# A change to a kernel

A Trainium2 kernel in Tile for eight cores. Each change is traced through the code before it is run; then its result is given, and at the end why.

## The inputs

From the reference program:

~~~python
D_MODEL = 2048
BATCH = 1
SEQ = 512
DEPTH = 1
HEAD_DIM = 128
CONV_WIDTH = D_MODEL // 2
CONV_GROUPS = CONV_WIDTH // HEAD_DIM
DIL_PAIRS = ((128, 1), (512, 4), (2048, 16))
N_DIL = len(DIL_PAIRS)
HEADS_PER_DIL = (D_MODEL // 2) // HEAD_DIM
N_PAT_HEADS = N_DIL * HEADS_PER_DIL
ATTN_OUT_WIDTH = HEADS_PER_DIL * HEAD_DIM
MIX_WIDTH = CONV_WIDTH + ATTN_OUT_WIDTH
QKV_WIDTH = N_PAT_HEADS * HEAD_DIM
PROJ_WIDTH = 3 * CONV_WIDTH + 3 * QKV_WIDTH
SPLITS = [CONV_WIDTH, 2 * CONV_WIDTH, 3 * CONV_WIDTH,
          3 * CONV_WIDTH + QKV_WIDTH, 3 * CONV_WIDTH + 2 * QKV_WIDTH]
D_FF = 256 * (-(-(8 * D_MODEL) // (3 * 256)))
N_BUCKETS = 32
MAX_DISTANCE = 2048
BLK = 128
LN_EPS = 1e-5
ALPHA = (2 * DEPTH) ** 0.25
BETA = (8 * DEPTH) ** -0.25
kernel_name = "hybrid_conv_dilated_attn_deepnorm_layer"
_drawn_inputs = setup_float32
def setup_float32(seed: int = 0) -> dict:
    key = jax.random.key(0)
    ks = jax.random.split(key, 13)
    f32 = jnp.float32
    col_scale = jnp.concatenate([
        jnp.full((CONV_WIDTH,), BETA, f32),
        jnp.ones((2 * CONV_WIDTH + 2 * QKV_WIDTH,), f32),
        jnp.full((QKV_WIDTH,), BETA, f32)])
    return {
        "x": jax.random.normal(ks[0], (BATCH, SEQ, D_MODEL), f32),
        "w_in": jax.random.normal(ks[1], (DEPTH, D_MODEL, PROJ_WIDTH), f32) * (D_MODEL ** -0.5) * col_scale,
        "conv_mix_w": jax.random.normal(ks[2], (DEPTH, 3, CONV_WIDTH), f32) * (3 ** -0.5),
        "w_out": jax.random.normal(ks[3], (DEPTH, MIX_WIDTH, D_MODEL), f32) * (MIX_WIDTH ** -0.5) * BETA,
        "ln1_g": 1.0 + 0.02 * jax.random.normal(ks[4], (DEPTH, D_MODEL), f32),
        "ln1_b": 0.02 * jax.random.normal(ks[5], (DEPTH, D_MODEL), f32),
        "w_up": jax.random.normal(ks[6], (DEPTH, D_MODEL, 2 * D_FF), f32) * (D_MODEL ** -0.5) * BETA,
        "ffn_conv_w": jax.random.normal(ks[7], (DEPTH, 3, 2 * D_FF), f32) * (3 ** -0.5),
        "ffn_conv_b": 0.02 * jax.random.normal(ks[8], (DEPTH, 2 * D_FF), f32),
        "w_down": jax.random.normal(ks[9], (DEPTH, D_FF, D_MODEL), f32) * (D_FF ** -0.5) * BETA,
        "ln2_g": 1.0 + 0.02 * jax.random.normal(ks[10], (DEPTH, D_MODEL), f32),
        "ln2_b": 0.02 * jax.random.normal(ks[11], (DEPTH, D_MODEL), f32),
        "rel_bias": 0.2 * jax.random.normal(ks[12], (N_BUCKETS, N_PAT_HEADS), f32),
    }
def setup_float32(seed=0):
    import zlib
    import numpy as np
    out = dict(_drawn_inputs(seed))
    spreads = {}
    factors = {'ln1_g': 7.775,
     'ln1_b': 7.433,
     'ffn_conv_b': 8.0,
     'ln2_g': 8.202,
     'ln2_b': 8.328,
     'rel_bias': 8.0}
    for name, (base, spread) in spreads.items():
        noise = np.random.default_rng([zlib.crc32(name.encode()), seed]).standard_normal(out[name].shape)
        drawn = base * np.exp(spread * noise) if base else spread * noise
        out[name] = __import__('jax').numpy.asarray(drawn.astype(out[name].dtype))
    for name, factor in factors.items():
        out[name] = (out[name] * factor).astype(out[name].dtype)
    return out
def setup_inputs():
    return {k: jnp.asarray(v).astype(jnp.bfloat16) for k, v in setup_float32(0).items()}
~~~

## The kernel

This version passes the check below. Lines that stand in the diff are not repeated here, as marked.

~~~python
import math
import ml_dtypes
import numpy as np
import concourse.bass as bass
from concourse import mybir
ALL = [list(range(8))]
BF = mybir.dt.bfloat16
F32 = mybir.dt.float32
ALU = mybir.AluOpType
ACT = mybir.ActivationFunctionType
AX = mybir.AxisListType
D = 2048
S = 512
HALF = 256
HD = 128
DILS = (1, 4, 16)
DFF = 5632
FC = DFF // 8
KT = D // 128
ALPHA = 2.0 ** 0.25
SCALE = HD ** -0.5
EPS = 1e-5
NEG = -1e30
def input_shard_spec():
    return {}
def _bucket(dist):
    n = np.maximum(dist, 1).astype(np.float32)
    large = 16 + (np.log(n / 16) / math.log(2048 / 16) * 16).astype(np.int32)
    large = np.minimum(large, 31)
    return np.where(dist < 16, dist, large).astype(np.int32)
def _onehot():
    m = np.zeros((33, 3, 640), np.float32)
    dist = 511 - np.arange(640)
    for g, dil in enumerate(DILS):
        ok = (dist >= 0) & (dist % dil == 0) & (dist // dil <= 128)
        b = _bucket(np.clip(dist, 0, None))
        for j in range(640):
            m[b[j] if ok[j] else 32, g, j] = 1.0
    return m.astype(ml_dtypes.bfloat16)
# ... lines 40 to 118 stand in the diff
                base = part * DFF
                nc.sync.dma_start(
                    cwr[11 * t + r0:11 * t + r0 + 5, :],
                    s_[bass.ds(pid * FC + base, 640)].rearrange("(i c) -> i c", c=128),
                )
                nc.sync.dma_start(
# ... lines 125 to 142 stand in the diff
                dst = xT[:, kk * 8:kk * 8 + 8, t * 128:(t + 1) * 128]
                if kk == 0:
# ... lines 145 to 190 stand in the diff
                nc.tensor.matmul(
# ... lines 192 to 217 stand in the diff
                spans.append((g, k0, off))
                off += 128 * (n + 1 - k0)
            W = off
            s_sb = T([128, 1280], F32, O_S, f"s_sb{n}")
            for g, k0, o in spans:
                w = 128 * (n + 1 - k0)
                ps = psum("s")
                nc.tensor.matmul(
                    ps[:, 0:w], qk[2 * g][:, n * 128:(n + 1) * 128], qk[2 * g + 1][:, k0 * 128:(n + 1) * 128],
                    start=True, stop=True,
                )
                nc.vector.tensor_tensor(s_sb[:, o:o + w], ps[:, 0:w], strips[:, g, 512 - w:512], ALU.add)
            st = sp.tile([128, 4], F32, tag="attst", bufs=2, name="attst")
            nc.vector.reduce_max(st[:, 0:1], s_sb[:, 0:W], axis=AX.X, negate=True)
            P = T([128, 1280], BF, O_S + 5120 + 2560 * (n % 2), f"P{n}")
# ... lines 233 to 248 stand in the diff
                    py[:], V[:, kb, g * 128:(g + 1) * 128], PT[:, i * 128:(i + 1) * 128],
                    start=i == 0, stop=i == len(blocks) - 1,
# ... lines 251 to 362 stand in the diff
            for tap in (1, 0):
                nc.vector.scalar_tensor_tensor(
# ... lines 365 to 400 stand in the diff
~~~

## The check

Each version is built for the chip and then run in the instruction-level simulator with its race detector on. The run must end, and the outputs must be finite and agree with the reference within bounds. A version can fail by a data race, a semaphore race, a deadlock, NaN or inf, wrong values, a read of memory that it has not written, or a refusal by the build. The simulator fills memory that was never written with NaN and refuses most reads of bytes that still belong to an earlier tile. Tile gives a tile its slot at its first write; tiles of one tag take their slots in the order in which the code first writes them, while other ready work may be reordered; a deadlock over slots is found when the kernel is built.

## Change 1, to the kernel above

~~~diff
--- before.py
+++ after.py
@@ -40,79 +40,92 @@
 def kernel(tc, ins, outs):
     nc = tc.nc
     out = outs[0]
+    x, w_in, w_up = ins["x"], ins["w_in"], ins["w_up"]
     pid = nc.sync.partition_id()
-    x = ins["x"]
-    w_in = ins["w_in"]
-    w_up = ins["w_up"]
+    ET = mybir.EngineType
+    SYNC = mybir.DependencyInfo(mybir.DependencyClass.Sync, mybir.DependencyReason.DATA)
+    def after(later, earlier):
+        tc.add_manual_dep(later.ins, earlier.ins.name, SYNC, reason="paces the weight loads")
+    bf16 = ml_dtypes.bfloat16
     onehot_d = nc.inline_tensor(_onehot(), name="onehot_c")
-    ident_d = nc.inline_tensor(np.eye(128).astype(ml_dtypes.bfloat16), name="ident_c")
-    flip_d = nc.inline_tensor(np.eye(128)[::-1].copy().astype(ml_dtypes.bfloat16), name="flip_c")
+    ident_d = nc.inline_tensor(np.eye(128).astype(bf16), name="ident_c")
+    flip_d = nc.inline_tensor(np.eye(128)[::-1].copy().astype(bf16), name="flip_c")
     p = np.arange(128)
-    blk = ((p[:, None] // 4) == (p[None, :] // 4)).astype(np.float32) / D
+    blk = ((p[:, None] // 8) == (p[None, :] // 8)).astype(np.float32) / D
     blk_d = nc.inline_tensor(blk, name="blk_c")
-    sel = np.zeros((16, 4, 128), np.float32)
+    sel = np.zeros((32, 4, 128), np.float32)
     for i in range(4):
-        for c in range(4):
-            sel[4 * i + c, i, c::4] = 1.0
-    sel_d = nc.inline_tensor(sel.astype(ml_dtypes.bfloat16), name="sel_c")
+        for c in range(8):
+            sel[8 * i + c, i, c::8] = 1.0
+    sel_d = nc.inline_tensor(sel.astype(bf16), name="sel_c")
     scr = nc.dram_tensor("bias_scr", [3, 640], BF)
+    O_WIN, O_XT, O_WUP, O_HT, O_R1, O_WOUT = 0, 49152, 65536, 110592, 126976, 143360
+    O_STRIP = O_WOUT + 8192
+    O_QK = O_STRIP + 3072
+    O_V = O_QK + 6144
+    O_CV = O_V + 3072
+    O_Y = O_CV + 5152
+    O_S = O_Y + 2048
+    O_PART = O_S + 5120 + 2 * 2560 + 2560
+    O_MISC = O_PART + 2 * 4096
+    O_FF = O_QK
+    O_UB = O_WOUT
+    MAIN = O_MISC
     with (
         tc.sbuf_pool(name="main", bufs=1) as mp,
         tc.sbuf_pool(name="small", bufs=1) as sp,
         tc.psum_pool(name="ps", bufs=1) as pp,
+        tc.manual_schedule(engines={ET.PE, ET.DVE, ET.Activation, ET.Pool, ET.SP}),
     ):
         def T(shape, dt, off, name):
             return mp.tile(shape, dt, name=name, offset=off)
         def psum(tag, shape=(128, 512), dt=F32):
             n = {"mm": 3, "s": 2, "pt": 1, "y": 1, "misc": 1}[tag]
             return pp.tile(list(shape), dt, tag=tag, bufs=n, name="ps_" + tag)
-        O_WIN, O_XT, O_WUP, O_HT, O_R1, O_WOUT = 0, 49152, 65536, 110592, 126976, 135168
-        O_STRIP, O_QK, O_V, O_CV, O_Y, O_S = 143360, 146432, 152576, 155648, 160800, 162848
-        O_PART, O_GB, O_XR, O_H1, O_Z = 175648, 179744, 183840, 185888, 187936
-        O_UB = O_WOUT
-        O_FF = 146496
-        xs = []
-        for t in range(4):
-            xt_ = T([128, D], BF, O_WUP + 4096 * t, f"xs{t}")
-            nc.sync.dma_start(xt_[:], x[0, t * 128:(t + 1) * 128, :])
-            xs.append(xt_)
-        ident = sp.tile([128, 128], BF, name="ident")
-        nc.scalar.dma_start(ident[:], ident_d[:, :])
-        flip = sp.tile([128, 128], BF, name="flip")
-        nc.scalar.dma_start(flip[:], flip_d[:, :])
         def wload(tile, base):
-            nc.sync.dma_start(
+            return nc.sync.dma_start(
                 tile,
                 w_in[0, :, bass.ds(pid * 128 + base, 128)].rearrange("(k p) c -> p k c", p=128),
             )
+        xs = [T([128, D], BF, O_WUP + 4096 * t, f"xs{t}") for t in range(4)]
         wq = [T([128, KT, 128], BF, O_WIN + 4096 * i, f"wq{i}") for i in range(6)]
         wv = T([128, 3, KT, 128], BF, O_WIN + 4096 * 6, "wv")
         wc = [T([128, KT, 128], BF, O_WIN + 4096 * (9 + i), f"wc{i}") for i in range(3)]
-        for g in range(3):
-            wload(wq[2 * g][:], 3072 + g * 1024)
-            wload(wq[2 * g + 1][:], 6144 + g * 1024)
+        ident = sp.tile([128, 128], BF, name="ident")
+        nc.scalar.dma_start(ident[:], ident_d[:, :])
+        def xload(t):
+            nc.sync.dma_start(xs[t][:], x[0, t * 128:(t + 1) * 128, :])
+        xload(0)
+        xload(1)
+        wload(wq[0][:], 3072)
+        xload(2)
+        xload(3)
         oh = T([33, 3, 640], BF, O_PART, "oh")
         nc.scalar.dma_start(oh[:], onehot_d[:, :, :])
+        flip = sp.tile([128, 128], BF, name="flip")
+        nc.scalar.dma_start(flip[:], flip_d[:, :])
+        wload(wq[1][:], 6144)
         tbl = sp.tile([33, 3], BF, name="tbl")
         nc.vector.memset(tbl[32:33, :], NEG)
         with nc.allow_non_contiguous_dma(reason="32 table entries"):
             for g in range(3):
                 nc.sync.dma_start(tbl[0:32, g:g + 1], ins["rel_bias"][:, bass.ds(pid + g * 8, 1)])
+        for g in (1, 2):
+            wload(wq[2 * g][:], 3072 + g * 1024)
+            wload(wq[2 * g + 1][:], 6144 + g * 1024)
         for g in range(3):
             wload(wv[:, g], 9216 + g * 1024)
         for i in range(3):
             wload(wc[i][:], 1024 * (0, 2, 1)[i])
-        wout = T([128, 2, D], BF, O_WOUT, "wout")
-        for i in range(2):
-            nc.sync.dma_start(wout[:, i, :], ins["w_out"][0, bass.ds(pid * 128 + 1024 * i, 128), :])
         blk_s = sp.tile([128, 128], F32, name="blk")
-        nc.scalar.dma_start(blk_s[:], blk_d[:, :])
-        sel_s = sp.tile([16, 4, 128], BF, name="sel")
-        nc.scalar.dma_start(sel_s[:], sel_d[:, :, :])
-        gbr = sp.tile([16, 512], BF, name="gbr")
+        nc.gpsimd.dma_start(blk_s[:], blk_d[:, :])
+        sel_s = sp.tile([32, 4, 128], BF, name="sel")
+        nc.gpsimd.dma_start(sel_s[:], sel_d[:, :, :])
+        gbr = sp.tile([32, 256], BF, name="gbr")
         for i, n in enumerate(("ln1_g", "ln1_b", "ln2_g", "ln2_b")):
-            nc.sync.dma_start(gbr[4 * i:4 * i + 4, :], ins[n][0, :].rearrange("(c f) -> c f", c=4))
+            nc.gpsimd.dma_start(gbr[8 * i:8 * i + 8, :], ins[n][0, :].rearrange("(c f) -> c f", c=8))
         cwr = sp.tile([47, 128], BF, name="cwr")
+        nc.sync.dma_start(cwr[44:47, :], ins["conv_mix_w"][0, :, bass.ds(pid * 128, 128)])
         srcs = [ins["ffn_conv_w"][0, t, :] for t in range(3)] + [ins["ffn_conv_b"][0, :]]
         for t, s_ in enumerate(srcs):
             for part, r0 in ((0, 0), (1, 6)):
@@ -125,18 +138,19 @@
                     cwr[11 * t + 5:11 * t + 6, 64 * part:64 * part + 64],
                     s_[bass.ds(pid * FC + base + 640, 64)].unsqueeze(0),
                 )
-        nc.sync.dma_start(cwr[44:47, :], ins["conv_mix_w"][0, :, bass.ds(pid * 128, 128)])
-        xres = [T([128, 512], BF, O_XR + 1024 * h, f"xres{h}") for h in range(2)]
-        for h in range(2):
-            for t in range(2):
-                nc.sync.dma_start(
-                    xres[h][64 * t:64 * t + 64, :],
-                    x[0, bass.ds(pid * 16 + h * HALF + t * 128, 16), :].rearrange("p (c f) -> (p c) f", c=4),
-                )
+        wout = T([128, 2, D], BF, O_WOUT, "wout")
+        for i in range(2):
+            nc.sync.dma_start(wout[:, i, :], ins["w_out"][0, bass.ds(pid * 128 + 1024 * i, 128), :])
+        xres = [sp.tile([128, 256], BF, name=f"xres{t}") for t in range(4)]
+        for t in range(4):
+            nc.sync.dma_start(
+                xres[t][:], x[0, bass.ds(pid * 16 + t * 128, 16), :].rearrange("p (c f) -> (p c) f", c=8)
+            )
         xT = T([128, KT, S], BF, O_XT, "xT")
-        for t in range(4):
+        qk = [T([128, S], BF, O_QK + 1024 * i, f"qk{i}") for i in range(6)]
+        def xpose(t):
             for kk in range(2):
-                pt = psum("mm", (128, 8, 128), BF)
+                pt = psum("s", (128, 8, 128), BF)
                 for j in range(8):
                     k = kk * 8 + j
                     nc.tensor.transpose(pt[:, j, :], xs[t][:, k * 128:(k + 1) * 128], ident[:])
@@ -145,46 +159,69 @@
                     nc.vector.tensor_copy(dst, pt[:])
                 else:
                     nc.scalar.copy(dst, pt[:])
-        bvec = sp.tile([1, 3, 640], BF, name="bvec")
+        def evict_qk(i, ps):
+            if i % 2 == 0:
+                nc.scalar.mul(qk[i][:], ps[:], SCALE)
+            else:
+                nc.vector.tensor_copy(qk[i][:], ps[:])
+        def proj_qk(i):
+            ps = psum("mm")
+            for k in range(KT):
+                nc.tensor.matmul(ps[:], wq[i][:, k, :], xT[:, k, :], start=k == 0, stop=k == KT - 1)
+            evict_qk(i, ps)
+        xpose(0)
+        xpose(1)
+        ps0 = psum("mm")
+        def proj_q0(t):
+            sl = slice(t * 128, (t + 1) * 128)
+            for k in range(KT):
+                nc.tensor.matmul(ps0[:, sl], wq[0][:, k, :], xT[:, k, sl], start=k == 0, stop=k == KT - 1)
+        proj_q0(0)
+        proj_q0(1)
+        xpose(2)
+        proj_q0(2)
+        xpose(3)
+        proj_q0(3)
+        evict_qk(0, ps0)
+        bvec = T([1, 3, 640], BF, O_PART + 3840, "bvec")
         for g in range(3):
             for hh in range(2):
-                ps = psum("misc", (1, 320))
+                ps = psum("s", (1, 320))
                 nc.tensor.matmul(ps[:], tbl[:, g:g + 1], oh[:, g, hh * 320:(hh + 1) * 320], start=True, stop=True)
                 nc.vector.tensor_copy(bvec[:, g, hh * 320:(hh + 1) * 320], ps[:])
-        nc.sync.dma_start(scr[:, :].unsqueeze(0), bvec[:])
+        nc.gpsimd.dma_start(scr[:, :].unsqueeze(0), bvec[:])
         strips = T([128, 3, 512], BF, O_STRIP, "strips")
         rows = T([128, 3, 512], BF, O_S, "rows")
-        nc.sync.dma_start(rows[:], bass.AP(scr, 0, [[1, 128], [640, 3], [1, 512]]))
+        nc.gpsimd.dma_start(rows[:], bass.AP(scr, 0, [[1, 128], [640, 3], [1, 512]]))
+        proj_qk(1)
+        proj_qk(2)
         for g in range(3):
-            ps = psum("misc")
+            ps = psum("s")
             nc.tensor.matmul(ps[:], flip[:], rows[:, g, :], start=True, stop=True)
             nc.vector.tensor_copy(strips[:, g, :], ps[:])
-        GB = T([128, 4, 512], BF, O_GB, "GB")
+        proj_qk(3)
+        GB = sp.tile([128, 4, 256], BF, name="GB")
         for i in range(4):
-            ps = psum("misc")
+            ps = psum("misc", (128, 256))
             nc.tensor.matmul(ps[:], sel_s[:, i, :], gbr[:], start=True, stop=True)
             nc.scalar.copy(GB[:, i, :], ps[:])
+        mhalf = sp.tile([128, 1], F32, name="mhalf")
+        nc.gpsimd.memset(mhalf[:], -0.5)
+        epsv = sp.tile([128, 2], F32, name="epsv")
+        nc.gpsimd.memset(epsv[:, 0:1], 0.0)
+        nc.gpsimd.memset(epsv[:, 1:2], EPS)
+        proj_qk(4)
+        proj_qk(5)
         cw = sp.tile([128, 47], F32, name="cw")
         ps = psum("misc", (128, 48), BF)
         nc.tensor.transpose(ps[:, 0:47], cwr[:], ident[0:47, 0:47])
         nc.vector.tensor_copy(cw[:], ps[:, 0:47])
-        mhalf = sp.tile([128, 1], F32, name="mhalf")
-        nc.gpsimd.memset(mhalf[:], -0.5)
-        qk = [T([128, S], BF, O_QK + 1024 * i, f"qk{i}") for i in range(6)]
         V = T([128, 4, 384], BF, O_V, "V")
         u_sb = T([128, S], BF, O_CV, "u_sb")
         tcv = T([128, S + 8], F32, O_CV + 1024, "tcv")
         ccv = T([128, S], F32, O_CV + 1024 + 2080, "ccv")
         yT = [T([128, S], BF, O_Y + 1024 * i, f"yT{i}") for i in range(2)]
-        nc.gpsimd.memset(tcv[:, 0:2], 0.0)
-        for i in range(6):
-            ps = psum("mm")
-            for k in range(KT):
-                nc.tensor.matmul(ps[:], wq[i][:, k, :], xT[:, k, :], start=k == 0, stop=k == KT - 1)
-            if i % 2 == 0:
-                nc.scalar.mul(qk[i][:], ps[:], SCALE)
-            else:
-                nc.vector.tensor_copy(qk[i][:], ps[:])
+        nc.vector.memset(tcv[:, 0:2], 0.0)
         def v_tile(t):
             ps = psum("mm")
             for k in range(KT):
@@ -192,26 +229,25 @@
                     ps[:, 0:384], xT[:, k, t * 128:(t + 1) * 128], wv[:, :, k, :], start=k == 0, stop=k == KT - 1
                 )
             nc.scalar.copy(V[:, t, :], ps[:, 0:384])
-        def conv_half(h):
+        def conv(i, h):
             lo, hi = h * HALF, (h + 1) * HALF
-            pss = []
-            for i in range(3):
-                ps = psum("mm")
-                for k in range(KT):
-                    nc.tensor.matmul(ps[:, 0:HALF], wc[i][:, k, :], xT[:, k, lo:hi], start=k == 0, stop=k == KT - 1)
-                if i == 0:
-                    nc.scalar.copy(u_sb[:, lo:hi], ps[:, 0:HALF])
-                elif i == 1:
-                    nc.vector.tensor_tensor(tcv[:, 2 + lo:2 + hi], u_sb[:, lo:hi], ps[:, 0:HALF], ALU.mult)
-                    c_ = ccv[:, lo:hi]
-                    nc.vector.tensor_scalar(c_, tcv[:, lo:hi], cw[:, 44:45], None, ALU.mult)
-                    for tap in (1, 2):
-                        nc.vector.scalar_tensor_tensor(
-                            c_, tcv[:, lo + tap:hi + tap], cw[:, 44 + tap:45 + tap], c_, ALU.mult, ALU.add
-                        )
-                else:
-                    nc.vector.tensor_tensor(yT[0][:, lo:hi], ccv[:, lo:hi], ps[:, 0:HALF], ALU.mult)
-        def attention(n):
+            ps = psum("mm")
+            for k in range(KT):
+                nc.tensor.matmul(ps[:, 0:HALF], wc[i][:, k, :], xT[:, k, lo:hi], start=k == 0, stop=k == KT - 1)
+            if i == 0:
+                nc.scalar.copy(u_sb[:, lo:hi], ps[:, 0:HALF])
+            elif i == 1:
+                nc.vector.tensor_tensor(tcv[:, 2 + lo:2 + hi], u_sb[:, lo:hi], ps[:, 0:HALF], ALU.mult)
+                c_ = ccv[:, lo:hi]
+                nc.vector.tensor_scalar(c_, tcv[:, lo:hi], cw[:, 44:45], None, ALU.mult)
+                for tap in (1, 2):
+                    nc.vector.scalar_tensor_tensor(
+                        c_, tcv[:, lo + tap:hi + tap], cw[:, 44 + tap:45 + tap], c_, ALU.mult, ALU.add
+                    )
+            else:
+                nc.vector.tensor_tensor(yT[0][:, lo:hi], ccv[:, lo:hi], ps[:, 0:HALF], ALU.mult)
+        att = {}
+        def scores(n):
             spans, off = [], 0
             for g in range(3):
                 k0 = max(0, n - 1) if g == 0 else 0
@@ -233,16 +269,21 @@
             nc.scalar.activation(P[:, 0:W], s_sb[:, 0:W], ACT.Exp, bias=st[:, 0:1], accum_out=st[:, 1:2])
             nc.vector.reciprocal(st[:, 2:3], st[:, 1:2])
             nc.vector.tensor_scalar(P[:, 0:W], P[:, 0:W], st[:, 2:3], None, ALU.mult)
+            att[n] = (P, [(g, k0 + j, o + 128 * j) for g, k0, o in spans for j in range(n + 1 - k0)])
+        def probsT(n):
+            P, blocks = att[n]
             PT = T([128, 1280], BF, O_S + 10240, f"PT{n}")
-            blocks = [(g, k0 + j, o + 128 * j) for g, k0, o in spans for j in range(n + 1 - k0)]
-            for b0 in range(0, len(blocks), 4):
-                nb = min(4, len(blocks) - b0)
-                pt = psum("pt", (128, 512), BF)
+            half = (len(blocks) + 1) // 2
+            for b0, nb, tag in ((0, half, "pt"), (half, len(blocks) - half, "misc")):
+                pt = psum(tag, (128, 1024), BF)
                 for j in range(nb):
                     o = blocks[b0 + j][2]
                     nc.tensor.transpose(pt[:, j * 128:(j + 1) * 128], P[:, o:o + 128], ident[:])
-                eng = nc.vector.tensor_copy if (b0 // 4) % 2 == 0 else nc.scalar.copy
+                eng = nc.vector.tensor_copy if b0 == 0 else nc.scalar.copy
                 eng(PT[:, b0 * 128:(b0 + nb) * 128], pt[:, 0:nb * 128])
+            att[n] = (PT, blocks)
+        def values(n):
+            PT, blocks = att[n]
             py = psum("y", (128, 128))
             for i, (g, kb, o) in enumerate(blocks):
                 nc.tensor.matmul(
@@ -251,112 +292,120 @@
                 )
             nc.scalar.copy(yT[1][:, n * 128:(n + 1) * 128], py[:])
         npart = [0]
-        def send_parts(cc, sem, recv, lhs, rhs, nk, h):
+        def send_tile(cc, sem, recv, lhs, rhs, nk, t, fine=False):
+            part = T([128, 8, 256], BF, O_PART + 4096 * (npart[0] % 2), f"part{npart[0]}")
+            npart[0] += 1
             inc = 0
-            for t in range(2):
-                tok = h * HALF + t * 128
-                for c in range(4):
-                    ps = psum("mm")
-                    for k in range(nk):
-                        nc.tensor.matmul(
-                            ps[:], lhs(k, tok), rhs(k, c), start=k == 0, stop=k == nk - 1
+            for c in range(4):
+                ps = psum("mm")
+                for k in range(nk):
+                    nc.tensor.matmul(
+                        ps[:], lhs(k)[:, t * 128:(t + 1) * 128], rhs(k, c), start=k == 0, stop=k == nk - 1
+                    )
+                dst = part[:, 2 * c:2 * c + 2, :].rearrange("p a b -> p (a b)")
+                if c % 2 == 0:
+                    nc.scalar.copy(dst, ps[:])
+                else:
+                    nc.vector.tensor_copy(dst, ps[:])
+                if fine:
+                    for e in (2 * c, 2 * c + 1):
+                        inc += cc.remote_dma_broadcast_einops(
+                            recv[e:128:8, :, :], part[:, e, :], remote_sem=sem, rearrange="R (S p) f -> S p R f"
                         )
-                    part = T([128, 512], BF, O_PART + 1024 * (npart[0] % 4), f"part{npart[0]}")
-                    npart[0] += 1
-                    if c % 2 == 0:
-                        nc.scalar.copy(part[:], ps[:])
-                    else:
-                        nc.vector.tensor_copy(part[:], ps[:])
-                    dst = recv[64 * t + c:64 * t + 64:4, :, :]
-                    inc += cc.remote_dma_broadcast_einops(
-                        dst, part[:], remote_sem=sem, rearrange="R (S p) f -> S p R f"
-                    )
+            if not fine:
+                inc = cc.remote_dma_broadcast_einops(
+                    recv[:], part[:], remote_sem=sem, rearrange="R (S p) c f -> S (p c) R f"
+                )
             cc.wait_inc(sem, inc, acquire=[recv[:]])
-        nst = [0]
-        def norm(recv, resid, gi, hname, off):
-            ps = psum("y")
-            for r in range(8):
-                nc.tensor.matmul(ps[:], ident[:], recv[:, r, :], start=r == 0, stop=r == 7)
-            z = T([128, 512], F32, O_Z, "z" + hname)
-            zz = T([128, 512], F32, O_Z + 2048, "zz" + hname)
-            st = sp.tile([128, 8], F32, tag="lnst", bufs=2, name="lnst")
-            nc.vector.scalar_tensor_tensor(z[:], resid[:], ALPHA, ps[:], ALU.mult, ALU.add, accum_out=st[:, 0:1])
-            nc.scalar.activation(zz[:], z[:], ACT.Square, accum_out=st[:, 1:2])
+        ln = {}
+        def norm_a(key, recv, resid, on_pe=False):
+            st = sp.tile([128, 8], F32, tag="lnst", bufs=4, name="lnst")
+            z = sp.tile([128, 256], F32, tag="z", bufs=4, name="z")
+            zz = sp.tile([128, 256], F32, tag="zz", bufs=2, name="zz")
+            if on_pe:
+                ps = psum("y", (128, 256))
+                for r in range(8):
+                    nc.tensor.matmul(ps[:], ident[:], recv[:, r, :], start=r == 0, stop=r == 7)
+                acc = ps[:]
+            else:
+                nc.vector.tensor_reduce(zz[:], recv[:].rearrange("p r f -> p f r"), AX.X, ALU.add)
+                acc = zz[:]
+            nc.vector.scalar_tensor_tensor(z[:], resid[:], ALPHA, acc, ALU.mult, ALU.add, accum_out=st[:, 0:1])
+            zq = sp.tile([128, 256], F32, tag="zq", bufs=2, name="zq")
+            nc.scalar.activation(zq[:], z[:], ACT.Square, accum_out=st[:, 1:2])
+            ln[key] = (z, st)
+        def norm_b(key, gi):
+            z, st = ln[key]
             pm = psum("misc", (128, 2))
             nc.tensor.matmul(pm[:], blk_s[:], st[:, 0:2], start=True, stop=True)
-            nc.vector.tensor_copy(st[:, 2:4], pm[:])
-            nc.vector.tensor_tensor(st[:, 4:5], st[:, 2:3], st[:, 2:3], ALU.mult)
-            nc.vector.scalar_tensor_tensor(st[:, 5:6], st[:, 3:4], EPS, st[:, 4:5], ALU.add, ALU.subtract)
+            nc.vector.tensor_tensor(st[:, 2:4], pm[:], epsv[:], ALU.add)
+            nc.vector.scalar_tensor_tensor(
+                st[:, 5:6], st[:, 2:3], st[:, 2:3], st[:, 3:4], ALU.mult, ALU.subtract, reverse1=True
+            )
             nc.gpsimd.tensor_tensor(st[:, 6:7], st[:, 5:6], mhalf[:], ALU.pow)
-            nc.vector.scalar_tensor_tensor(zz[:], z[:], st[:, 2:3], GB[:, gi, :], ALU.subtract, ALU.mult)
-            hh = T([128, 512], BF, off, hname)
-            nc.vector.scalar_tensor_tensor(hh[:], zz[:], st[:, 6:7], GB[:, gi + 1, :], ALU.mult, ALU.add)
-            return hh
-        h1 = []
+            nc.vector.scalar_tensor_tensor(z[:], z[:], st[:, 2:3], GB[:, gi, :], ALU.subtract, ALU.mult)
+            name = f"h{gi}_{key[1]}"
+            if gi:
+                hh = T([128, 256], BF, O_XT + 14336 + 512 * key[1], name)
+            else:
+                hh = sp.tile([128, 256], BF, name=name)
+            nc.vector.scalar_tensor_tensor(hh[:], z[:], st[:, 6:7], GB[:, gi + 1, :], ALU.mult, ALU.add)
+            ln[key] = hh
         hT = [T([128, 8, 512], BF, O_HT + 8192 * h, f"hT{h}") for h in range(2)]
-        def mix_half(h):
-            recv = T([128, 8, 512], BF, O_R1, f"recv1_{h}")
-            with tc.collective(replica_groups=ALL, shared_outs=[recv[:], hT[h][:]], sems=2) as cc:
-                send_parts(
-                    cc, cc.sems[0], recv,
-                    lambda k, tok: yT[k][:, tok:tok + 128],
-                    lambda k, c: wout[:, k, c * 512:(c + 1) * 512], 2, h,
-                )
-                hh = norm(recv, xres[h], 0, f"h1_{h}", O_H1 + 1024 * h)
-                h1.append(hh)
-                pt = psum("misc", (128, 4, 128), BF)
-                for j in range(4):
+        recv1 = [T([128, 8, 256], BF, O_R1 + 4096 * t, f"recv1_{t}") for t in range(4)]
+        def gather_h(cc, sem, h):
+            hs = sp.tile([128, 2, 8, 2, 16], BF, tag="hs", bufs=2, name="hs")
+            for t in range(2):
+                hh = ln["m", 2 * h + t]
+                pt = psum("misc", (128, 2, 128), BF)
+                for j in range(2):
                     nc.tensor.transpose(pt[:, j, :], hh[:, j * 128:(j + 1) * 128], ident[:])
-                hs = sp.tile([128, 4, 4, 32], BF, tag="hs", bufs=2, name="hs")
-                nc.vector.tensor_copy(hs[:], pt[:].rearrange("d j (tp c) -> d j c tp", c=4))
-                inc = cc.remote_dma_broadcast_einops(
-                    hT[h][:], hs[:].rearrange("d j c tp -> d (j c tp)"), remote_sem=cc.sems[1],
-                    repeat="R p f -> S p R f",
-                )
-                cc.wait_inc(cc.sems[1], inc, acquire=[hT[h][:]])
-        v_tile(0)
-        v_tile(1)
-        attention(0)
-        attention(1)
-        conv_half(0)
-        mix_half(0)
-        v_tile(2)
-        v_tile(3)
-        attention(2)
-        attention(3)
-        conv_half(1)
-        mix_half(1)
+                src = pt[:].rearrange("d j (p c) -> d j c p", c=8)
+                for j in range(2):
+                    if t == 0:
+                        nc.vector.tensor_copy(hs[:, j, :, t, :], src[:, j])
+                    else:
+                        nc.scalar.copy(hs[:, j, :, t, :], src[:, j])
+            inc = cc.remote_dma_broadcast_einops(
+                hT[h][:], hs[:].rearrange("d j c t p -> d (j c t p)"), remote_sem=sem, repeat="R p f -> S p R f"
+            )
+            cc.wait_inc(sem, inc, acquire=[hT[h][:]])
         wup = T([128, KT, 2 * FC], BF, O_WUP, "wup")
-        for (dst0, src0, n) in ((0, 0, 704), (768, DFF, 640), (704, DFF + 640, 64)):
-            for q in range(4):
-                nc.sync.dma_start(
+        wdn = T([128, 6, D], BF, O_WIN, "wdn")
+        actT = T([128, 6, S], BF, O_WIN + 24576 + 32768, "actT")
+        ub = T([128, 11, S + 2], BF, O_UB, "ub")
+        nff = [0]
+        loads = []
+        def paced(dma, gate=None):
+            if len(loads) >= 2:
+                after(dma, loads[-2])
+            if gate is not None:
+                after(dma, gate)
+            loads.append(dma)
+        def load_up(q, gate=None):
+            rows_ = slice(q * 512, (q + 1) * 512)
+            for (dst0, src0, n) in ((0, 0, 704), (768, DFF, 640), (704, DFF + 640, 64)):
+                paced(nc.sync.dma_start(
                     wup[:, 4 * q:4 * q + 4, dst0:dst0 + n],
-                    w_up[0, q * 512:(q + 1) * 512, bass.ds(pid * FC + src0, n)].rearrange("(k p) c -> p k c", p=128),
-                )
-        wdn = T([128, 6, D], BF, O_WIN, "wdn")
-        nc.gpsimd.memset(wdn[64:128, 5, :], 0.0)
-        for i in range(5):
-            nc.sync.dma_start(wdn[:, i, :], ins["w_down"][0, bass.ds(pid * FC + i * 128, 128), :])
-        nc.sync.dma_start(wdn[0:64, 5, :], ins["w_down"][0, bass.ds(pid * FC + 640, 64), :])
-        actT = T([128, 6, S], BF, O_XT, "actT")
-        nc.gpsimd.memset(actT[64:128, 5, :], 0.0)
-        ub = T([128, 11, S + 2], BF, O_UB, "ub")
-        nc.gpsimd.memset(ub[:, :, 0:2], 0.0)
-        nff = [0]
+                    w_up[0, rows_, bass.ds(pid * FC + src0, n)].rearrange("(k p) c -> p k c", p=128),
+                ), gate)
+        def load_down():
+            nc.gpsimd.memset(wdn[64:128, 5, :], 0.0)
+            for i in range(5):
+                paced(nc.sync.dma_start(wdn[:, i, :], ins["w_down"][0, bass.ds(pid * FC + i * 128, 128), :]))
+            paced(nc.sync.dma_start(wdn[0:64, 5, :], ins["w_down"][0, bass.ds(pid * FC + 640, 64), :]))
         def up_conv(i, h):
             lo, hi = h * HALF, (h + 1) * HALF
-            ps = psum("mm" if i % 2 else "s")
+            ps = psum(("mm", "s")[nff[0] % 2])
             po = ps[:, 0:HALF].rearrange("c (t r p) -> c t r p", t=2, r=8)
+            hv = hT[h][:].rearrange("d r (j c t p) -> d j c t r p", j=2, c=8, t=2)
             for kt in range(KT):
-                c, j = kt // 4, kt % 4
-                rhs = hT[h][:].rearrange("d r (j c t p) -> d j c t r p", j=4, c=4, t=2)[:, j, c]
                 nc.tensor.matmul(
-                    po, wup[:, kt, i * 128:(i + 1) * 128], rhs, start=kt == 0, stop=kt == KT - 1
+                    po, wup[:, kt, i * 128:(i + 1) * 128], hv[:, kt % 2, kt // 2], start=kt == 0, stop=kt == KT - 1
                 )
             nc.scalar.copy(ub[:, i, 2 + lo:2 + hi], ps[:, 0:HALF])
-            slot = nff[0] % 6
+            cv = T([128, HALF], F32, O_FF + 1024 * (nff[0] % 6), f"cv{nff[0]}")
             nff[0] += 1
-            cv = T([128, HALF], F32, O_FF + 1024 * slot, f"cv{nff[0]}")
             nc.vector.tensor_scalar(
                 cv[:], ub[:, i, 2 + lo:2 + hi], cw[:, 22 + i:23 + i], cw[:, 33 + i:34 + i], ALU.mult, ALU.add
             )
@@ -365,36 +414,101 @@
                     cv[:], ub[:, i, tap + lo:tap + hi], cw[:, 11 * tap + i:11 * tap + i + 1], cv[:], ALU.mult, ALU.add
                 )
             return cv
-        def ffn_half(h):
+        def up_pair(i, h):
             lo, hi = h * HALF, (h + 1) * HALF
-            for i in (5, 0, 1, 2, 3, 4):
-                ca = up_conv(i, h)
-                sg = sp.tile([128, HALF], BF, tag="sg", bufs=2, name="sg")
-                if i == 5:
-                    nc.scalar.activation(sg[0:64, :], ca[64:128, :], ACT.Silu)
-                    nc.vector.tensor_tensor(actT[0:64, 5, lo:hi], ca[0:64, :], sg[0:64, :], ALU.mult)
-                else:
-                    cg = up_conv(6 + i, h)
-                    nc.scalar.activation(sg[:], cg[:], ACT.Silu)
-                    nc.vector.tensor_tensor(actT[:, i, lo:hi], ca[:], sg[:], ALU.mult)
-            recv = T([128, 8, 512], BF, O_WIN + 24576, f"recv3_{h}")
-            fin = T([128, 8, 512], BF, O_WIN + 32768 + 8192 * h, f"fin{h}")
-            with tc.collective(replica_groups=ALL, shared_outs=[recv[:], fin[:]], sems=2) as cc:
-                send_parts(
-                    cc, cc.sems[0], recv,
-                    lambda k, tok: actT[:, k, tok:tok + 128],
-                    lambda k, c: wdn[:, k, c * 512:(c + 1) * 512], 6, h,
-                )
-                yy = norm(recv, h1[h], 2, f"y_{h}", O_FF + 8192 + 1024 * h)
-                inc = cc.remote_dma_broadcast_einops(
-                    fin[:], yy[:], remote_sem=cc.sems[1], repeat="R p f -> S p R f"
-                )
-                cc.wait_inc(cc.sems[1], inc, acquire=[fin[:]])
-            for t in range(2):
-                tok = h * HALF + t * 128
-                nc.sync.dma_start(
-                    out[0, tok:tok + 128, :].rearrange("(r p) (c f) -> (p c) r f", r=8, c=4),
-                    fin[64 * t:64 * t + 64, :, :],
-                )
-        ffn_half(0)
-        ffn_half(1)
+            ca = up_conv(i, h)
+            sg = sp.tile([128, HALF], BF, tag="sg", bufs=2, name="sg")
+            if i == 5:
+                nc.scalar.activation(sg[0:64, :], ca[64:128, :], ACT.Silu)
+                nc.vector.tensor_tensor(actT[0:64, 5, lo:hi], ca[0:64, :], sg[0:64, :], ALU.mult)
+            else:
+                cg = up_conv(6 + i, h)
+                nc.scalar.activation(sg[:], cg[:], ACT.Silu)
+                nc.vector.tensor_tensor(actT[:, i, lo:hi], ca[:], sg[:], ALU.mult)
+        def store(t, fin):
+            nc.sync.dma_start(
+                out[0, t * 128:(t + 1) * 128, :].rearrange("(r p) (c f) -> (p c) r f", r=8, c=8), fin[:]
+            )
+        mix = (lambda k: yT[k], lambda k, c: wout[:, k, c * 512:(c + 1) * 512], 2)
+        down = (lambda k: actT[:, k, :], lambda k, c: wdn[:, k, c * 512:(c + 1) * 512], 6)
+        scores(0)
+        scores(1)
+        v_tile(0)
+        v_tile(1)
+        conv(0, 0)
+        probsT(0)
+        conv(1, 0)
+        values(0)
+        probsT(1)
+        conv(2, 0)
+        values(1)
+        with tc.collective(
+            replica_groups=ALL, shared_outs=[r[:] for r in recv1] + [h[:] for h in hT], sems=6
+        ) as cc:
+            load_up(0)
+            send_tile(cc, cc.sems[0], recv1[0], *mix, 0)
+            send_tile(cc, cc.sems[1], recv1[1], *mix, 1)
+            for q in (1, 2, 3):
+                load_up(q, cc.last_trigger)
+            scores(2)
+            v_tile(2)
+            scores(3)
+            v_tile(3)
+            norm_a(("m", 0), recv1[0], xres[0])
+            conv(0, 1)
+            probsT(2)
+            norm_a(("m", 1), recv1[1], xres[1])
+            conv(1, 1)
+            norm_b(("m", 0), 0)
+            values(2)
+            probsT(3)
+            norm_b(("m", 1), 0)
+            conv(2, 1)
+            gather_h(cc, cc.sems[4], 0)
+            values(3)
+            send_tile(cc, cc.sems[2], recv1[2], *mix, 2)
+            send_tile(cc, cc.sems[3], recv1[3], *mix, 3)
+            load_down()
+            nc.gpsimd.memset(actT[64:128, 5, :], 0.0)
+            nc.vector.memset(ub[:, :, 0:2], 0.0)
+            up_pair(5, 0)
+            up_pair(0, 0)
+            norm_a(("m", 2), recv1[2], xres[2])
+            norm_a(("m", 3), recv1[3], xres[3])
+            up_pair(1, 0)
+            norm_b(("m", 2), 0)
+            norm_b(("m", 3), 0)
+            up_pair(2, 0)
+            gather_h(cc, cc.sems[5], 1)
+        recv3 = [T([128, 8, 256], BF, O_WIN + 24576 + 4096 * t, f"recv3_{t}") for t in range(4)]
+        fin = [T([128, 8, 256], BF, O_WIN + 40960 + 4096 * t, f"fin{t}") for t in range(4)]
+        def finish(cc, t):
+            norm_b(("f", t), 2)
+            inc = cc.remote_dma_broadcast_einops(
+                fin[t][:], ln["f", t][:], remote_sem=cc.sems[4 + t], repeat="R p f -> S p R f"
+            )
+            cc.wait_inc(cc.sems[4 + t], inc, acquire=[fin[t][:]])
+            store(t, fin[t])
+        with tc.collective(
+            replica_groups=ALL, shared_outs=[r[:] for r in recv3] + [f[:] for f in fin], sems=8
+        ) as cc:
+            up_pair(3, 0)
+            up_pair(4, 0)
+            send_tile(cc, cc.sems[0], recv3[0], *down, 0)
+            send_tile(cc, cc.sems[1], recv3[1], *down, 1)
+            up_pair(5, 1)
+            up_pair(0, 1)
+            norm_a(("f", 0), recv3[0], ln["m", 0])
+            norm_a(("f", 1), recv3[1], ln["m", 1])
+            up_pair(1, 1)
+            finish(cc, 0)
+            finish(cc, 1)
+            up_pair(2, 1)
+            up_pair(3, 1)
+            up_pair(4, 1)
+            send_tile(cc, cc.sems[2], recv3[2], *down, 2)
+            send_tile(cc, cc.sems[3], recv3[3], *down, 3, fine=True)
+            norm_a(("f", 2), recv3[2], ln["m", 2])
+            finish(cc, 2)
+            norm_a(("f", 3), recv3[3], ln["m", 3], on_pe=True)
+            finish(cc, 3)
~~~

### Trace

1. The diff, in its order.
- Setup: `after` adds manual Sync edges; `blk` and `sel` go from groups of 4 to groups of 8.
- Offsets: one chain now runs from `O_WOUT = 143360`; `O_FF = O_QK` replaces the constant 146496; `O_UB = O_WOUT` stays. `manual_schedule` fixes five engine queues.
- Loads: reordered, some moved to gpsimd queues; `gbr` is [32,256]; `xres` is four small tiles.
- Projection: `xpose` uses tag "s"; `proj_q0` fills one bank in four slices; `bvec` moves to `O_PART + 3840`.
- Attention splits into `scores`, `probsT`, `values`; the transposes use "pt" and "misc".
- `send_tile`, `norm_a`, `norm_b` and `gather_h` replace the half-sequence forms, with 6 and 8 semaphores.
- FFN: paced loads, `up_pair`, `recv3`, `fin`, stores per 128 tokens.

2. Offsets in bytes. `wup` is 16·1408·2 = 45056, so 65536..110592. `hT` ends at 126976. `recv1` is 4·4096, ending at 143360. `wout` ends at 151552, strips at 154624, `qk` at 160768, V at 163840, the conv tiles at 168992, `yT` at 171040, the S area (12800) at 183840, the parts at 192032.

3. Does the small pool fit above that? Rounding each tile up to 32 bytes: ident 256, flip 256, tbl 32, blk 512, sel 1024, gbr 512, cwr 256 make 2848. xres 2048, GB 2048, mhalf 32, epsv 32, cw 192, lnst 128 bring 7328. z 4096, zz 2048, zq 2048, the four `h0_` tiles 2048, hs 2048, sg 1024 bring 20640. 192032 + 20640 = 212672. The Trainium skill's SBUF page gives about 208 KiB usable, 212992. It fits, with little to spare.

4. PSUM: mm 3, s 2, pt 1, y 1, misc 1 is eight banks. The widest transpose tile is 1024 BF columns, 2048 bytes, exactly one. In `probsT(3)` there are 2+4+4 = 10 blocks, so 5 per tile, 640 columns. Closed.

5. `proj_q0` issues `start` four times in one bank. Does a later start spoil an earlier slice? The skill's PSUM page says first_mm clears bits over the bank and not data. Each slice finishes its 16 matmuls before the next begins, and no slice is accumulated afterwards. Closed.

6. The reused early tiles. `oh` is 3·640·2 = 3840 bytes, so `bvec` runs from 3840 to 7680 inside the 8192 of the parts. `rows` (3072 at `O_S`) is read by the flip matmuls before `scores(0)` writes `s_sb0`. `PT1` follows `values(0)`, `PT3` follows `values(2)`, and `P2` follows `probsT(0)`. No conflict in order.

7. The FFN tiles in the low region. `wdn` takes 0..24576, `recv3` 24576..40960, `fin` 40960..57344, `actT` 57344 + 6144 = 63488, and the `h2_` tiles 63488..65536. These are disjoint. Their earlier holders `wq`, `wv`, `wc` and `xT` are last read by `proj_qk(5)`, `v_tile(3)` and `conv(2, 1)`, before `load_down()` in text order.

8. `ub` and `cv`. `ub = T([128, 11, S + 2], BF, O_UB, "ub")` is 11·514·2 = 11308 bytes, from 143360 to 154668. `cv` starts at `O_FF + 1024 * (nff[0] % 6)` with `O_FF = O_QK` = 154624. Is 154668 at or below 154624? It is not: wout plus strips is 8192 + 3072 = 11264, and `ub` is 44 bytes longer. Before the change, `ub` ended at 135168 + 11308 = 146476 and `O_FF` was 146496, 64 bytes past the old `O_QK` of 146432, so the tiles were clear of one another. The diff drops that gap.

9. First trip. `nc.vector.memset(ub[:, :, 0:2], 0.0)` gives `ub` its place once `wout`, strips and `qk0` are released. `up_pair(5, 0)` calls `up_conv(5, 0)` with `nff[0]` = 0: ACT copies into `ub[:, 5, 2:258]`, then DVE's first write to `cv0` wants 154624..155648. Its bytes 154624..154668 belong to `ub`, namely the last 22 columns of chunk 10.

10. Can `ub` be released before that write? A release depends on all accessors. `up_pair(0, 0)` uses `ub` next, and `up_pair(4, 1)` still writes `ub[:, 10, 258:514]` and reads it on DVE. Those DVE reads stand behind the `cv0` write in the fixed DVE order, and the same `tensor_scalar` that writes `cv0` itself reads `ub[:, 5, ...]`. So `cv0` needs the release of `ub`, and that release needs the very instruction that writes `cv0`, plus later ones. The circle closes on every schedule, since both places are fixed offsets.

11. Does `cv6` or another slot matter? Slots 1 to 5 begin at 155648 and beyond, clear of `ub`; only slot 0 (`cv0`, `cv6`, ...) collides. Nothing lets `cv0` take other bytes.

12. Remaining places, briefly. The `norm_b` arithmetic: mean·mean minus (E+eps), reversed, gives var+eps, and `epsv` holds 0 and EPS, both memset by gpsimd earlier. `sel` and `gbr` agree on 32 rows. `hs` columns (j c t p) match the view in `up_conv`. Semaphores: `gather_h` uses 4 and 5 of 6, `finish` 4..7 of 8. The `paced` edges point to earlier loads only.

13. Weighing. The space sum, PSUM use and data layouts hold. The overlap of `ub` with slot 0 of `cv` by 44 bytes is certain. With tiles taking a place only after the earlier holder's release, it should show as a slot cycle when the kernel is built. If overlapping places were not made to wait, the clash would instead appear as a read of another tile's bytes or wrong values, which ranks lower. The forecast is a deadlock.

Verdict before the run: it deadlocks (chance of passing: 4 in 100).

### Result

The version deadlocked.

~~~text
concourse.bass_interp.DeadlockException: Deadlock detected!
Tile cv0_993 (needed by I-994, InstTensorScalarPtr from kernel.py::409) is waiting for a slot of tag 'offset=154624 bytes=1024 bufs=1 align_bytes=32' of pool 'main' (bufs=1); live tiles on the bytes of that tag's free slots: ub_499.
If tiles on the same bytes must be live at the same time, give one of them other bytes, for example with offset= or a larger ring window.
Core 0, ins I-995, InstTensorScalarPtr from kernel.py::413 deadlocked waiting for instruction I-994, InstTensorScalarPtr from kernel.py::409 to complete in instruction I-995
Core 0, ins I-996, InstTensorScalarPtr from kernel.py::413 deadlocked waiting for instruction I-995, InstTensorScalarPtr from kernel.py::413 to complete in instruction I-996
Core 0, ins I-998, InstActivation from kernel.py::422 deadlocked waiting for instruction I-996, InstTensorScalarPtr from kernel.py::413 to complete in instruction I-998
Core 0, ins I-999, InstTensorTensor from kernel.py::423 deadlocked waiting for instruction I-996, InstTensorScalarPtr from kernel.py::413 to complete in instruction I-999
Core 0, ins I-999, InstTensorTensor from kernel.py::423 deadlocked waiting for instruction I-998, InstActivation from kernel.py::422 to complete in instruction I-999
Core 0, ins I-1017, InstTensorCopy from kernel.py::406 deadlocked waiting for instruction I-998, InstActivation from kernel.py::422 to start in instruction I-1017
Core 0, ins I-1019, InstTensorScalarPtr from kernel.py::409 deadlocked waiting for instruction I-1017, InstTensorCopy from kernel.py::406 to complete in instruction I-1019
Core 0, ins I-1019, InstTensorScalarPtr from kernel.py::409 deadlocked waiting for instruction I-999, InstTensorTensor from kernel.py::423 to start in instruction I-1019
Core 0, ins I-1020, InstTensorScalarPtr from kernel.py::413 deadlocked waiting for instruction I-1017, InstTensorCopy from kernel.py::406 to complete in instruction I-1020
[cut]
~~~

## Trying a fix

Steps 8 to 10 found it: `cv0_993` waits at offset 154624 for `ub_499`, which `ub` holds up to 154668. The line at fault is `O_FF = O_QK`. One repair is to start the `cv` slots past `ub`; 64 bytes restore the old distance.

~~~diff
--- before.py
+++ after.py
@@ -69,5 +69,5 @@
     O_PART = O_S + 5120 + 2 * 2560 + 2560
     O_MISC = O_PART + 2 * 4096
-    O_FF = O_QK
+    O_FF = O_QK + 64
     O_UB = O_WOUT
     MAIN = O_MISC
~~~

The slots now start at 154688, 20 bytes past `ub`, on a 32-byte boundary. Slot 5 ends at 160832, so it takes the first 64 bytes of `V`. The last reads of `V` are in `values(3)`, before any `up_conv`, so it can be released. The pool's highest byte does not move. The remaining risk is a second fault in the later collective or the paced loads, which the deadlock would have hidden. Chance of passing: 83 in 100.

The patched version passed the check.

The run confirms that moving `O_FF` by 64 bytes is enough, and that slot 5 over the first bytes of `V` does no harm in the check. It does not isolate that overlap, and the patched version was not run on a chip. The patch cures the fault and gives up only the start of the ring exactly at `O_QK`. An `O_FF` computed from the end of `ub` and rounded up to 32 bytes gives the same 154688.

## Why change 1 failed

The rule, which the message prints, is that tiles on the same bytes cannot be live at once. A tile is released only after all its accessors, so one that is still to be read cannot make room for a write it feeds. The earlier kernel was protected by its separate constants: `ub` ended at 135168 + 11308 = 146476, below `O_FF` = 146496.

On a chip. The build stops while the instructions are being ordered, so no program exists and nothing reaches a chip.

The trace in hindsight. The forecast was right, by the real cause. Step 8 decided it, and steps 9 and 10 followed it to the right write.

Step 12 is false in "The `paced` edges point to earlier loads only": `load_up(q, cc.last_trigger)` passes a gate for q = 1, 2, 3, and `after(dma, gate)` ties those loads to the collective's last trigger too.

The result settles step 13's doubt: overlapping places were made to wait, so the clash shows as a slot cycle and not as a read of another tile's bytes. Step 3's sum is false by an omission: it leaves out the unchanged `attst` tiles, `[128, 4]` in F32 with `bufs=2`, which are 2·32 = 64 bytes by its own rounding. The small pool is then 20704 bytes, the total 212736, and 64 bytes fewer are spare. The conclusion that it fits stands, since the patched version leaves that pool unchanged and passes.

To carry over. When hand-placed offsets are rewritten as a chain, compare each reused region's end, start plus bytes per partition, with the start of every tile live beside it. A tile overlaid on two smaller ones may be slightly longer than both together.
